# A change to a kernel

A Trainium2 kernel in Tile. Each change is traced through the code before it is run; then its result is given, and at the end why.

## The inputs

From the reference program:

~~~python
D_MODEL = 1024
BATCH = 1
SEQ = 1024
DEPTH = 1
CHUNK = 64
D_POOL = D_MODEL // 2
POOL_WINDOWS = (2, 4, 8, 16)
POOL_GROUPS = len(POOL_WINDOWS)
POOL_GC = D_POOL // POOL_GROUPS
D_MLSTM = D_MODEL // 2
N_HEADS = 4
HEAD_DIM = D_MLSTM // N_HEADS
CONV_K = 4
N_GROUPS = 4
EXPERTS_PER_GROUP = 8
N_EXPERTS = N_GROUPS * EXPERTS_PER_GROUP
TOP_K = 2
D_EXPERT = D_MODEL // 2
MOE_BLOCK = 128
EPS = 1e-6
SPLIT_SIZES = (D_POOL, D_MLSTM, D_MLSTM, D_MLSTM, D_MLSTM, N_HEADS, N_HEADS, D_MODEL, D_MODEL)
N_IN = sum(SPLIT_SIZES)
DEPTH_2 = 2
D_INNER = 2 * D_MODEL
N_BRANCH = 4
BRANCH_W = D_INNER // N_BRANCH
HGRN_HEADS = 4
RET_HEADS = 4
RET_DECAY_EXP0 = 5.0
ROPE_BASE = 10000.0
SSM_HEAD_DIM = 64
SSM_HEADS = BRANCH_W // SSM_HEAD_DIM
SSM_GROUPS = 2
SSM_STATE = 128
SSM_CONV = 4
SSM_CONV_CH = BRANCH_W + 2 * SSM_GROUPS * SSM_STATE
SSM_DT_MIN = 0.001
SSM_DT_MAX = 0.1
GLA_HEADS = 4
GLA_KEY_W = BRANCH_W // 2
GLA_LOWRANK = 16
GLA_GATE_TEMP = 16.0
def setup_inputs(seed=0):
    out = dict(first_inputs(seed))
    for name, value in second_inputs(seed + 1).items():
        if name != "x":
            out[name + "_2"] = value
    return out
def setup_inputs(seed=0):
    import zlib
    import numpy as np
    out = dict(_drawn_inputs(seed))
    spreads = {}
    factors = {'b_rg': 8.0, 'ssm_a_log_2': 3.661, 'ssm_d_2': 8.0, 'ssm_norm_g_2': 2.908}
    for name, (base, spread) in spreads.items():
        noise = np.random.default_rng([zlib.crc32(name.encode()), seed]).standard_normal(out[name].shape)
        drawn = base * np.exp(spread * noise) if base else spread * noise
        out[name] = jnp.asarray(drawn.astype(out[name].dtype))
    for name, factor in factors.items():
        out[name] = (out[name] * factor).astype(out[name].dtype)
    return out
~~~

## The kernel

This version passes the check below. Parts that the changes do not touch are left out, as marked.

~~~python
import numpy as np
import concourse.bass as bass
import concourse.tile as tile
from concourse import mybir
F32 = mybir.dt.float32
F32R = mybir.dt.float32r
BF16 = mybir.dt.bfloat16
I32 = mybir.dt.int32
AF = mybir.ActivationFunctionType
ALU = mybir.AluOpType
AX = mybir.AxisListType
PSUM = bass.MemoryType.PSUM
P = 128
T = 1024
D = 1024
NT = T // P
KD = D // P
EPS = 1e-6
NH = 4
# ... lines 20 to 26 left out
class Kernel:
# ... lines 28 to 30 left out
        self.ins = ins
        self.n = 0
        self.open = []
        self.ps = self.pool("ps", 4, space=PSUM)
        self.pt = self.pool("pt", 4, space=PSUM)
        self.const = self.pool("const", 1)
        self.wp = self.pool("wp", 2)
        c = ins["c_tri"]
        self.ident = self.const.tile([P, P], F32, name="ident")
# ... lines 40 to 44 left out
    def pool(self, name, bufs, **kw):
        cm = self.tc.tile_pool(name=name, bufs=bufs, reuse_waits="tile", **kw)
# ... lines 47 to 58 left out
    def uid(self, s):
        self.n += 1
        return f"{s}{self.n}"
    def split(self, raw, hi, lo, eng=None):
        nc = self.nc
        nc.scalar.activation(hi, raw, AF.Copy)
        (eng or nc.vector).tensor_tensor(lo, raw, f32(hi), op=ALU.subtract)
        return hi, lo
    def wslice(self, pieces, k, pool=None, tag="w", bufs=None):
        nc = self.nc
        cols = sum(p.shape[1] for p in pieces)
        sh = [P, k, cols]
        raw = self.wp.tile(sh, F32, name=self.uid("wr"), tag="w", bufs=8)
        c0 = 0
        for p in pieces:
            n = p.shape[1]
            nc.sync.dma_start(raw[:, :, c0:c0 + n], p.rearrange("(k p) c -> p k c", p=P))
            c0 += n
        pl, kw = (pool, {"tag": tag, "bufs": bufs}) if pool else (self.wp, {"tag": "w", "bufs": 8})
        hi = pl.tile(sh, F32R, name=self.uid("wh"), **kw)
        lo = pl.tile(sh, F32R, name=self.uid("wl"), **kw)
        return self.split(raw, hi, lo)
    def mm3(self, out, a, b, k0=0, k1=None, start=True, stop=True):
        nc = self.nc
        (ah, al), (bh, bl) = a, b
        n = k1 - k0
        for i, k in enumerate(range(k0, k1)):
            nc.tensor.matmul(out, lhsT=ah(k), rhs=bh(k), start=(start and i == 0), stop=False)
            nc.tensor.matmul(out, lhsT=ah(k), rhs=bl(k), start=False, stop=False)
            nc.tensor.matmul(out, lhsT=al(k), rhs=bh(k), start=False, stop=(stop and i == n - 1))
    def rows_to_cols(self, vecs, name):
        nc = self.nc
        tot = sum(int(v.shape[0]) // P for _, v in vecs)
        rows = self.const.tile([P, P], F32, name=name + "_r", tag="rows")
        r = 0
        out = {}
        cols = self.const.tile([P, tot], F32, name=name + "_c")
        assert tot <= P
        for key, v in vecs:
            n = int(v.shape[0]) // P
            nc.scalar.dma_start(rows[r:r + n, :], v.rearrange("(n p) -> n p", p=P))
            out[key] = cols[:, r:r + n]
            r += n
        pt = self.pt.tile([P, P], F32, name=self.uid("rc"), tag="pt")
# ... lines 103 to 113 stand in the diff
        V.tensor_tensor(u, u, t, op=ALU.mult)
        V.scalar_tensor_tensor(y, u, 1.875, y, op0=ALU.add, op1=ALU.mult)
        V.tensor_tensor(t, y, y, op=ALU.mult)
        V.scalar_tensor_tensor(t, t, -0.5, x, op0=ALU.mult, op1=ALU.mult)
        V.scalar_tensor_tensor(y, t, 1.5, y, op0=ALU.add, op1=ALU.mult)
    def rstd(self, out, ms, scale, tmp, eps=EPS):
        self.nc.vector.tensor_scalar(tmp, ms, scale, eps, op0=ALU.mult, op1=ALU.add)
        self.rsqrt(out, tmp)
    def mixer(self, x, x1_cb):
        nc, ins = self.nc, self.ins
# ... lines 124 to 128 left out
        xp = self.pool("mx_x", 2)
        hh = [hp.tile([P, KD, 512], F32R, name=f"hh{i}") for i in range(2)]
        hl = [hp.tile([P, KD, 512], F32R, name=f"hl{i}") for i in range(2)]
        for half in range(2):
            xn = []
            for i in range(0, 4, 2):
                ss, l, rs = (sm.tile([P, 2], F32, name=self.uid(nm), tag=nm, bufs=4) for nm in ("ss", "l", "rs"))
# ... lines 136 to 139 left out
                    sq = xp.tile([P, D], F32, name=self.uid("sq"), tag="sq", bufs=1)
# ... lines 141 to 157 left out
        def proj_fm(c0, nft, cb, ticks=2):
# ... lines 159 to 181 left out
        for half in range(2):
# ... lines 183 to 191 left out
        rcnt = up.tile([P, 4, 16], F32, name="rcnt")
# ... lines 193 to 257 left out
        rows = self.mlstm_rows(vp, sm, ifr)
# ... lines 259 to 264 left out
                    pend[nm, h] = vp.tile([P, 4 + T], F32, name=self.uid("cv"), tag="cv", bufs=2)
# ... lines 266 to 294 left out
            th = sp.tile([P, 512], F32, name=self.uid("th"), tag="th")
# ... lines 296 to 310 left out
            th = sp.tile([P, 512], F32, name=self.uid("th"), tag="th")
# ... lines 312 to 325 left out
        w_out = ins["w_out"][0]
        ws = [[self.wslice([w_out[q * 512:(q + 1) * 512, s * 256:(s + 1) * 256]], 4, pool=op, tag="wo", bufs=16) for q in range(2)] for s in range(4)]
# ... lines 328 to 347 left out
        nc, ins = self.nc, self.ins
# ... lines 349 to 354 left out
        pt = self.pt.tile([P, 512], F32, name=self.uid("ift"), tag="pt")
        for a in range(2):
            nc.tensor.transpose(pt[0:R32, a * P:(a + 1) * P], ifc[:, a * 4:a * 4 + 4].rearrange("p h c -> p (h c)"), self.ident)
        rows = vp.tile([P, 4 + T], F32, name=self.uid("rows"), tag="cv", bufs=2)
# ... lines 359 to 362 left out
        nc.scalar.activation(w, w, AF.Exp, scale=-1.0)
# ... lines 364 to 391 left out
        nc.scalar.activation(mloc, m, AF.Exp, scale=-1.0)
# ... lines 393 to 395 left out
        cols = vp.tile([P, 3, NH, NT], F32, name="cols")
        p3 = self.pt.tile([P, 512], F32, name=self.uid("ct"), tag="pt")
        for a, src in enumerate((iv, fv, mloc)):
# ... lines 399 to 406 left out
        rd, cols, ng = rows
# ... lines 408 to 410 left out
        for half in range(2):
# ... lines 412 to 462 left out
        nc.vector.tensor_tensor(nv, nv, mu.unsqueeze(2).to_broadcast([P, NT, P]), op=ALU.subtract)
        sq = vp.tile([P, 4 + T], F32, name=self.uid("nsq"), tag="cv", bufs=2)[:, 0:T].rearrange("p (c t) -> p c t", t=P)
        nc.scalar.activation(sq, nv, AF.Square)
        var = s8("var8")
        nc.vector.tensor_reduce(var, sq, axis=AX.X, op=ALU.add)
        nc.vector.tensor_tensor(var, var, r, op=ALU.mult)
        nc.vector.tensor_tensor(var, var, r, op=ALU.mult)
        rt, tmp = s8("rt8"), s8("tp8")
        self.rstd(rt, var, 1.0 / P, tmp)
        nc.vector.tensor_tensor(rt, rt, r, op=ALU.mult)
        nc.vector.tensor_tensor(sq, nv, rt.unsqueeze(2).to_broadcast([P, NT, P]), op=ALU.mult)
# ... lines 474 to 477 left out
        for half in range(2):
            hs = slice(half * 512, half * 512 + 512)
            pt = self.pt.tile([P, 512], F32, name=self.uid("th"), tag="pt")
# ... lines 481 to 487 left out
        nc, ins, tc = self.nc, self.ins, self.tc
# ... lines 489 to 507 left out
        ts = slice(i * P, (i + 1) * P)
# ... lines 509 to 525 left out
        ss, l, rs = c1("rss"), c1("rl"), c1("rrs")
        nc.scalar.activation(h, xt, AF.Square, accum_out=ss)
# ... lines 528 to 532 left out
        nc, ins, mo = self.nc, self.ins, self.mo
        rp = self.pool("route", 1, side="right")
        V = nc.vector
# ... lines 536 to 541 left out
        tri = tl("rtri", 2, P)
# ... lines 543 to 559 left out
        V.tensor_tensor(ex, gl, bc(gmx, 4), op=ALU.subtract)
        nc.scalar.activation(ex, ex, AF.Exp)
        sg = tl("sg", NT)
        V.tensor_reduce(sg, ex, axis=AX.X, op=ALU.add)
# ... lines 564 to 567 left out
        V.tensor_tensor(es, es, bc(m1, 8), op=ALU.subtract)
        V.scalar_tensor_tensor(e1, oh1, NEG, es, op0=ALU.mult, op1=ALU.add)
        m2, ix2, _ = first_max(e1, 8, "b")
# ... lines 571 to 574 left out
        V.tensor_tensor(ohe, io32, bc(ec, 32), op=ALU.is_equal)
# ... lines 576 to 578 left out
        pr = self.pt.tile([P, 512], F32, name=self.uid("rk"), tag="pt")
# ... lines 580 to 585 left out
        V.scalar_tensor_tensor(den, m2, 1.0, sg, op0=ALU.add, op1=ALU.mult)
# ... lines 587 to 590 left out
        V.tensor_tensor(gwl, gw2, f32(gwh), op=ALU.subtract)
# ... lines 592 to 596 left out
        V.tensor_scalar(ovi, ovi, 7, None, op0=ALU.arith_shift_right)
        V.tensor_scalar(ov, ovi, 0.0, None, op0=ALU.max)
        V.tensor_tensor_scan(ob, ones, ov, 0.0, op0=ALU.mult, op1=ALU.add)
        oe = tl("oe", 32)
        V.tensor_tensor(oe, ob, ov, op=ALU.subtract)
# ... lines 602 to 605 left out
        V.tensor_reduce(r, t3, axis=AX.X, op=ALU.add)
        t4 = tl("t4", 2, NT, 32)
        V.tensor_tensor(t4, ohe, oe.unsqueeze(1).unsqueeze(1).to_broadcast([P, 2, NT, 32]), op=ALU.mult)
        V.tensor_reduce(oo, t4, axis=AX.X, op=ALU.add)
        ri, q = ti("ri", 2, NT), tl("q", 2, NT)
        V.tensor_copy(ri, r)
        V.tensor_scalar(ri, ri, 7, None, op0=ALU.arith_shift_right)
        V.tensor_copy(q, ri)
        V.scalar_tensor_tensor(slot, q, -float(P), r, op0=ALU.mult, op1=ALU.add)
        V.tensor_scalar(big, q, 1.0, None, op0=ALU.min)
        V.tensor_tensor(q, q, oo, op=ALU.add)
        V.scalar_tensor_tensor(q, q, 31.0, ec, op0=ALU.add, op1=ALU.subtract)
        V.tensor_tensor(q, q, big, op=ALU.mult)
        V.tensor_tensor(blk, ec, q, op=ALU.add)
# ... lines 620 to 625 left out
                po = rp.tile([P, NT // 2, P], F32R, name=self.uid("po"), tag="po", bufs=4)
# ... lines 627 to 640 left out
        for n, (po, pb, c, sl) in enumerate(parts):
# ... lines 642 to 649 left out
        be = self.be = mo.tile([P, 16], F32, name="be")
        V.scalar_tensor_tensor(obz, ixf[:, 0:32], 0.0, ob, op0=ALU.mult, op1=ALU.add)
        V.tensor_tensor(cmp, obz.unsqueeze(1).to_broadcast([P, 16, 32]), bc(iot[:, 0:16], 32), op=ALU.is_le)
        V.tensor_reduce(be, cmp, axis=AX.X, op=ALU.add)
# ... lines 654 to 667 left out
    def expert_weights(self, e, parts, eng=None):
        nc, ins = self.nc, self.ins
        tiles = []
# ... lines 671 to 696 left out
                    self.gin = self.gp.tile([P, D], F32, name="gin")
# ... lines 698 to 717 left out
        for ps, w in ((pg, tiles[0:4]), (pu, tiles[4:8])):
# ... lines 719 to 722 left out
        th = ep.tile([P, 512], F32, name=self.uid("eth"), tag="eth", bufs=2)
        nc.scalar.activation(th, pg, AF.Tanh, scale=0.5)
# ... lines 725 to 838 left out
    def block2_begin(self):
        nc, ins, tc = self.nc, self.ins, self.tc
        self.xTd = tc.dram_tile([D, T], F32, name="xTd")
        self.yd = tc.dram_tile([2 * D, T], F32, name="yd")
        bp = self.bp = self.pool("b2", 1)
        self.order = (0, 3, 2, 1)
        self.hp2 = self.pool("b2h", 1)
    def block2_consts(self):
        nc, ins, bp = self.nc, self.ins, self.bp
# ... lines 848 to 854 stand in the diff
        nc.gpsimd.tensor_copy(self.trir, self.tril)
        self.rdec = ld("rdec", ins["c_rdec"])
        self.rq = ld("rqd", ins["c_rqd"])
        self.rk = ld("rkd", ins["c_rkd"])
# ... lines 859 to 862 left out
    def norm_fm(self, l, half, xT, pool):
        nc = self.nc
        m = self.mod[l]
        t2 = lambda nm, bufs=2: pool.tile([P, 512], F32, name=self.uid(nm), tag=nm, bufs=bufs)
        acc = t2("nacc")
        for k in range(KD):
            if k == 0:
                nc.scalar.activation(acc, xT[k], AF.Square)
            else:
                sq = t2("nsq")
# ... lines 873 to 888 left out
    def layer(self, l, last):
        nc, ins = self.nc, self.ins
        w_in, w_out = ins["w_in_2"][l], ins["w_out_2"][l]
        cc, m = self.cc2[l], self.mod[l]
        hh, hl = self.hh, self.hl
# ... lines 894 to 900 stand in the diff
        late = []
        def flush(n=1):
            for _ in range(min(n, len(late))):
                late.pop(0)()
        c4 = lambda ap: ap.rearrange("p (c t) -> p c t", t=P)
        cs = lambda c: slice(c * P, (c + 1) * P)
        def pbank(nm):
            return self.pt.tile([P, 512], F32, name=self.uid(nm), tag="pt")
        def fms(parts, hold=False):
            ws = [self.wslice([w_in[:, c0:c0 + P]], KD) for c0, _ in parts]
# ... lines 911 to 920 left out
        def tm(pieces, cb):
            n = sum(p.shape[1] for p in pieces)
            ws = [self.wslice([p[q * 512:(q + 1) * 512] for p in pieces], 4) for q in range(2)]
            for i in range(NT):
                half, t0 = divmod(i * P, 512)
                ts = slice(t0, t0 + P)
                ps = self.ps.tile([P, 512], F32, name=self.uid("pj"), tag="ps")
                for q in range(2):
                    wh, wl = ws[q]
                    self.mm3(ps[:, :n], (lambda k: hh[half][q * 4 + k][:, ts], lambda k: hl[half][q * 4 + k][:, ts]),
                             (lambda k: wh[:, k], lambda k: wl[:, k]), 0, 4, start=(q == 0), stop=(q == 1))
# ... lines 932 to 934 left out
        def silu2(dst, src):
            th = t5("sth", "t2")[:, 0:src.shape[-1]]
# ... lines 937 to 963 stand in the diff
            nc.scalar.activation(sq, po, AF.Square)
            nc.scalar.activation(on, po, AF.Copy)
            s4 = lambda nm: sp.tile([P, 4], F32, name=self.uid(nm), tag=nm, bufs=2)
            ms, tmp, rs = s4("oms"), s4("otm"), s4("ors")
            nc.vector.tensor_reduce(ms, c4(sq), axis=AX.X, op=ALU.add)
            self.rstd(rs, ms, 1.0 / P, tmp, eps)
            nc.vector.tensor_tensor(c4(on), c4(on), rs.unsqueeze(2).to_broadcast([P, 4, P]), op=ALU.mult)
            def rest():
# ... lines 972 to 978 stand in the diff
            S = t5("S")
            if half == 0:
                nc.gpsimd.memset(S[:, 0:P], 0.0)
            else:
                nc.gpsimd.tensor_copy(S[:, 0:P], S0)
            nxt = sp.tile([P, P], F32, name=self.uid("Sn"), tag="Sn", bufs=2) if half == 0 else None
            ps = pbank("st")
            for c in range(3 if half else 4):
                for p0, n, v in heads:
                    nc.tensor.matmul(ps[p0:p0 + n, cs(c)], lhsT=kt[:, c * P + p0:c * P + p0 + n], rhs=v[half][:, cs(c)], start=True, stop=True)
                dst = nxt if c == 3 else S[:, cs(c + 1)]
                nc.vector.scalar_tensor_tensor(dst, S[:, cs(c)], decay(c), ps[:, cs(c)], op0=ALU.mult, op1=ALU.add)
            return S, nxt
        def o_in(half, at, v):
            ps = pbank("oo")
            for c in range(4):
                nc.tensor.matmul(ps[:, cs(c)], lhsT=at[:, cs(c)], rhs=v[half][:, cs(c)], start=(c == 0), stop=False)
            return ps
        def o_from(ps, half, q, S):
            for c in range(4):
# ... lines 999 to 1004 stand in the diff
            bh = lambda ap: ap.unsqueeze(1).to_broadcast([P, nh] + list(ap.shape[1:]))
            for half in H2:
                for j, at in enumerate(ats):
                    ps = pbank("dg")
                    for c in range(4):
# ... lines 1010 to 1016 stand in the diff
                nj = 256 // B
                for half in H2:
                    ps = pbank("lv")
                    for c in range(4):
# ... lines 1021 to 1027 stand in the diff
                    pv = cur[half][:, 0:2 * nj].rearrange("p (j two) -> p j two", two=2)
                    kv = k[half].rearrange("p (j two b) -> p j two b", two=2, b=B)
                    bc = lambda ap: ap.unsqueeze(2).to_broadcast([P, nj, B])
                    for j in range(nh):
# ... lines 1032 to 1038 stand in the diff
            S0 = None
            for half in H2:
                ps = pbank("kt")
                for c in range(4):
                    nc.tensor.transpose(ps[:, cs(c)], k[half][:, cs(c)], self.ident)
                kt = t5("kt")
                nc.scalar.activation(kt, ps, AF.Copy)
                po = [o_in(half, at[half], v) for (_, _, v), at in zip(heads, ats)]
                S, S0 = states(half, S0, kt, heads, lambda c: cur[half][:, c:c + 1])
# ... lines 1048 to 1060 left out
        def hgrn():
            if l:
# ... lines 1063 to 1070 left out
                nc.vector.reciprocal(mx, mx)
                nc.vector.tensor_tensor(lb, mx, e1, op=ALU.mult)
# ... lines 1073 to 1084 stand in the diff
                    c = ch[:, h:h + 1] if l else 0.5
                    nc.vector.tensor_scalar(r, r, c, c, op0=ALU.mult, op1=ALU.add)
                    nc.vector.tensor_tensor(k_, k_, r, op=ALU.mult)
# ... lines 1088 to 1105 stand in the diff
            wg = bp.tile([16, 256], F32, name=self.uid("wgk"), tag="wgk")
            nc.scalar.dma_start(wg, ins["gla_w_gk2_2"][l])
            g2 = cols_scaled("gon", 0.5)
            def gates_f(pr, lrT):
                f = pair("f")
                for half in H2:
# ... lines 1112 to 1130 left out
                def q_cb(half, ps):
                    for j in range(2):
                        ch = slice(j * 64, j * 64 + 64)
                        nc.gpsimd.memset(q[half][64 - j * 64:128 - j * 64, j], 0.0)
                        nc.scalar.activation(q[half][ch, j], ps[ch], AF.Copy)
# ... lines 1136 to 1141 left out
        def retention():
            g2 = cols_scaled("ron", 0.5)
# ... lines 1144 to 1147 left out
            def rot_cb(dst):
                def cb(half, ps):
                    sw, d = t5("rsw", "t2"), dst[half]
                    nc.scalar.activation(sw[0:64], ps[64:128], AF.Copy)
                    nc.scalar.activation(sw[64:128], ps[0:64], AF.Copy)
                    nc.vector.tensor_tensor(d, ps, cos[half], op=ALU.mult)
                    nc.vector.tensor_tensor(sw, sw, sin[half], op=ALU.mult)
# ... lines 1155 to 1161 stand in the diff
                fm(2048 + h * P, rot_cb(q))
                fm(2560 + h * P, rot_cb(k))
                vf = v[h % 2]
                S0 = None
                for half in H2:
                    at, kt = t5("at"), t5("kt")
# ... lines 1168 to 1173 left out
                    po = o_in(half, at, vf)
                    nc.vector.tensor_tensor(c4(q[half]), c4(q[half]), self.rq[:, h].unsqueeze(1).to_broadcast([P, 4, P]), op=ALU.mult)
                    S, S0 = states(half, S0, kt, [(0, P, vf)], lambda c: self.rk[:, 4 + h:5 + h])
# ... lines 1177 to 1180 left out
        def ssd():
# ... lines 1182 to 1186 left out
            def steps():
# ... lines 1188 to 1216 left out
                nc.vector.tensor_scalar(dt, dt, 0.125, None, op0=ALU.mult)
# ... lines 1218 to 1228 stand in the diff
                    o = dst[half]
                    nc.scalar.activation(o, c[:, 0:512], AF.Identity, scale=cc["cw0"][:, j:j + 1], bias=cc["cb"][:, j:j + 1])
# ... lines 1231 to 1234 left out
            def norm(gr, half, xs, ms, rs, tmp):
                c0 = half * 4
# ... lines 1237 to 1240 left out
                def rest():
# ... lines 1242 to 1245 left out
                    for j, pt in enumerate(pts):
                        yo, r = xs[half * 2 + j], 8 + gr * 2 + j
                        nc.scalar.activation(yo, pt, AF.Copy, scale=cc["son"][:, gr * 2 + j:gr * 2 + j + 1])
                        nc.gpsimd.dma_start(self.yd[r * P:(r + 1) * P, hsl[half]], yo)
                late.append(rest)
            for gr in range(2):
                gs = slice(gr * 4, gr * 4 + 4)
                h4 = lambda ap: ap.rearrange("p (h d) -> p h d", d=64)
# ... lines 1254 to 1260 stand in the diff
                    silu2(zc(i), ps[:, 0:256])
                    if gr == 0:
                        nc.vector.tensor_copy(dt[:, i], ps[:, 256:264])
                pieces = [w_in[:, 4096 + gr * 256:4096 + (gr + 1) * 256]]
# ... lines 1265 to 1271 stand in the diff
                    o = pair("f")
                    conv(gr * 2 + j, o)
                    for half in H2:
                        pt = pbank("sxt")
                        for c in range(4):
                            nc.tensor.transpose(pt[:, cs(c)], o[half][:, cs(c)], self.ident)
# ... lines 1278 to 1280 left out
                S = None
                ms, rs, tmp = (bp.tile([P, NT], F32, name=self.uid(nm), tag=nm, bufs=2) for nm in ("sms", "srs", "stm"))
# ... lines 1283 to 1303 left out
                for c in range(NT):
# ... lines 1305 to 1316 left out
                    if c < NT - 1:
# ... lines 1318 to 1326 left out
                        S = S2
# ... lines 1328 to 1336 left out
        for b in self.order:
# ... lines 1338 to 1341 left out
        xp = self.pool("ly_x", 1, side="right")
        self.xp2 = xp
        if not last:
            self.h_begin()
        w_of = lambda ft: [self.wslice([w_out[q * D:(q + 1) * D, ft * P:(ft + 1) * P]], KD) for q in range(2)]
        korder = [0, 1, 2, 3, 12, 13, 14, 15, 8, 9, 10, 11, 4, 5, 6, 7]
        ys = [[], []]
        def y_rows(half, i):
            k = korder[2 * i]
            yr = self.wp.tile([P, 2, 512], F32, name=self.uid("yr"), tag="w", bufs=8)
            eng = nc.gpsimd if i == 7 and half == 0 else nc.sync
            eng.dma_start(yr, self.yd[k * P:(k + 2) * P, hsl[half]].rearrange("(k p) t -> p k t", p=P))
            for j in range(2):
                if half and i < 4:
                    yt = [yp.tile([P, 512], F32R, name=self.uid("y"), tag="y", bufs=16) for _ in range(2)]
# ... lines 1357 to 1359 left out
        for i in range(8):
            if i == 2:
                ws = w_of(0)
            y_rows(0, i)
        for half in range(2):
            xT = []
            for ft in range(KD):
                x = xp.tile([P, 512], F32, name=self.uid("xT"), tag="xT", bufs=14 if last else 12)
                nc.gpsimd.dma_start(x, self.xTd[ft * P:(ft + 1) * P, hsl[half]])
# ... lines 1369 to 1378 stand in the diff
                    y_rows(1, ft // 2)
# ... lines 1380 to 1400 stand in the diff
                    nc.tensor.transpose(pt[:, j * P:(j + 1) * P], xT[q * 4 + j][:, i * P:(i + 1) * P], self.ident)
                nc.scalar.activation(o[:, q * 512:q * 512 + 512], pt, AF.Square, accum_out=ss[:, q:q + 1])
                pts.append(pt)
            c1 = lambda nm: xp.tile([P, 1], F32, name=self.uid(nm), tag=nm, bufs=2)
            s1, l1, rs = c1("fs1"), c1("fl1"), c1("frs")
            nc.vector.tensor_tensor(s1, ss[:, 0:1], ss[:, 1:2], op=ALU.add)
            self.rstd(rs, s1, 1.0 / D, l1)
            for q in range(2):
                sl = slice(q * 512, q * 512 + 512)
                nc.vector.scalar_tensor_tensor(o[:, sl], pts[q], rs, self.fg[:, sl], op0=ALU.mult, op1=ALU.mult)
            r = (half * 4 + i) * P
            nc.sync.dma_start(self.out[r:r + P, :], o)
    def block2(self, x_in, out):
# ... lines 1414 to 1416 left out
        xp = self.pool("b2_x", 1, side="right")
        gin = self.gin
        m = self.mod[0]
# ... lines 1420 to 1432 stand in the diff
                for j in range(2):
                    x = xl[i + j]
                    xg = xp.tile([P, D], F32, name=self.uid("cg"), tag="cx", bufs=16)
                    nc.vector.tensor_tensor(xg, x, gin, op=ALU.mult)
                    nc.scalar.activation(x, x, AF.Square, accum_out=st[:, j:j + 1])
                    nc.scalar.activation(x, xg, AF.Square, accum_out=st[:, 2 + j:3 + j])
                    xs.append((x, xg))
# ... lines 1440 to 1446 stand in the diff
                    x2.append((xg, r[:, j:j + 1]))
            self.hh[half] = [self.htile() for _ in range(KD)]
            self.hl[half] = [self.htile() for _ in range(KD)]
            for k in range(KD):
# ... lines 1451 to 1462 left out
        for half, x2 in enumerate(x2s):
            for x, r in x2:
                nc.vector.tensor_scalar(x, x, r, None, op0=ALU.mult)
            for k in range(KD):
                pt = self.pt.tile([P, 512], F32, name=self.uid("xt"), tag="pt")
                for i in range(4):
                    nc.tensor.transpose(pt[:, i * P:(i + 1) * P], x2[i][0][:, k * P:(k + 1) * P], self.ident)
                x = xp.tile([P, 512], F32, name=self.uid("xT"), tag="xT", bufs=6)
                nc.scalar.activation(x, pt, AF.Copy)
                nc.gpsimd.dma_start(self.xTd[k * P:(k + 1) * P, half * 512:half * 512 + 512], x)
        self.close(xp, self.gp, self.mo)
# ... lines 1474 to 1480 stand in the diff
    tri[2] = s <= t
    tri[3] = s < t
# ... lines 1483 to 1493 stand in the diff
    rqd = np.zeros((P, 4, P), np.float32)
    rkd = np.zeros((P, 8), np.float32)
    for h in range(4):
        d = pos[None, :] - pos[:, None]
        rdec[:, h] = np.where(d >= 0, np.exp(lg[h] * np.maximum(d, 0)), 0.0) * P ** -0.5
        rqd[:, h] = np.exp(lg[h] * (pos + 1))[None, :]
        rkd[:, h] = np.exp(lg[h] * (P - 1 - pos)) * P ** -0.5
        rkd[:, 4 + h] = np.exp(lg[h] * P)
    inv = (np.float32(10000.0) ** (-np.arange(0, P, 2, dtype=np.float32) / np.float32(P))).astype(np.float32)
    ang = (np.arange(T, dtype=np.float32)[None, :] * inv[:, None]).astype(np.float32).astype(np.float64)
    rope = np.stack([np.concatenate([np.cos(ang)] * 2), np.concatenate([-np.sin(ang), np.sin(ang)])]).astype(np.float32)
    iota = np.zeros((2, P, P), np.float32)
    iota[0] = np.arange(P)[None, :]
    iota[1, :, 0:NT] = np.arange(P)[:, None] + P * np.arange(NT)[None, :] + 1
# ... lines 1508 to 1514 stand in the diff
        "norm_g_2", "w_in_2", "hgrn_lb_logits_2", "hgrn_onorm_g_2", "ret_onorm_g_2", "ssm_conv_w_2", "ssm_conv_b_2",
# ... lines 1516 to 1546 left out
~~~

## The check

Each version is built for the chip and then run in the instruction-level simulator with its race detector on. The run must end, and the outputs must be finite and agree with the reference within bounds. A version can fail by a data race, a semaphore race, a deadlock, NaN or inf, wrong values, a read of memory that it has not written, or a refusal by the build. The simulator fills memory that was never written with NaN and refuses most reads of bytes that still belong to an earlier tile. Tile gives a tile its slot at its first write; tiles of one tag take their slots in the order in which the code first writes them, while other ready work may be reordered; a deadlock over slots is found when the kernel is built.

## Change 1, to the kernel above

~~~diff
--- before.py
+++ after.py
@@ -103,11 +103,13 @@
         nc.tensor.transpose(pt[:, :tot], rows[:tot, :], self.ident[:tot, :tot])
         nc.vector.tensor_copy(cols, pt[:, :tot])
         return out
-    def rsqrt(self, y, x):
+    def rsqrt(self, y, x, eng=None):
         V = self.nc.vector
         n = int(np.prod(x.shape[1:]))
         t, u = (self.const.tile(list(x.shape), F32, name=self.uid("nwt"), tag=f"nwt{n}", bufs=2) for _ in range(2))
         V.tensor_scalar(y.bitcast(I32), x.bitcast(I32), -0.5, float(0x5F3759DF), op0=ALU.mult, op1=ALU.add)
+        if eng:
+            V = eng
         V.tensor_tensor(t, y, y, op=ALU.mult)
         V.tensor_tensor(t, t, x, op=ALU.mult)
         V.tensor_scalar(u, t, 0.375, -1.25, op0=ALU.mult, op1=ALU.add)
@@ -848,7 +850,9 @@
         self.onesm = bp.tile([P, P], F32, name="onesm")
         nc.vector.memset(self.onesm, 1.0)
         ld = lambda nm, src, dt=F32: (lambda t: (nc.sync.dma_start(t, src), t)[1])(bp.tile(list(src.shape), dt, name=nm))
-        self.mask = ld("vmask", ins["c_vmask"], I32)
+        pmask = ld("pmask", ins["c_pmask"], I32)
+        self.pmask = [pmask[:, i] for i in range(2)]
+        self.turn = ld("turn", ins["c_tri"][5])
         self.triu = ld("triu", ins["c_tri"][2])
         self.tril = ld("tril", ins["c_tri"][4])
         self.trir = bp.tile([P, P], F32R, name="trir")
@@ -894,7 +898,7 @@
         sp = self.pool("ly", 1)
         H2 = range(2)
         hsl = [slice(half * 512, half * 512 + 512) for half in H2]
-        bufs = {"q": 3, "k": 4, "f": 4, "gate": 6, "v": 8, "at": 4, "pr": 2, "kt": 2, "S": 3, "on": 3, "sq": 2, "t2": 4}
+        bufs = {"q": 3, "k": 2, "f": 2, "gate": 6, "v": 8, "at": 4, "pr": 1, "kt": 2, "S": 3, "on": 3, "sq": 2, "t2": 4}
         def t5(nm, tag=None, shape=None, dt=F32):
             tag = tag or nm
             return sp.tile(shape or [P, 512], dt, name=self.uid(nm), tag=tag, bufs=bufs[tag])
@@ -937,27 +941,38 @@
             nc.scalar.activation(th, src, AF.Tanh, scale=0.5)
             nc.vector.scalar_tensor_tensor(dst, th, 1.0, src, op0=ALU.add, op1=ALU.mult)
         def pair(nm):
+            if nm in ("q", "k", "f"):
+                t = t5(nm, shape=[P, 2, 512])
+                return [t[:, half] for half in H2]
             return [t5(nm) for _ in H2]
-        def q_pair():
-            q = t5("q", shape=[P, 2, 512])
-            return [q[:, half] for half in H2]
         def gate_cb(g):
             return lambda half, ps: silu2(g[half], ps)
         def gate_fm(c0, g=None, hold=False):
             g = g or pair("gate")
             fm(c0, gate_cb(g), hold)
             return g
-        def v_tm(c0, extra=None):
+        def v_tm(c0, extra=None, turn=False):
             vs = [pair("v") for _ in range(2)]
+            tmp = []
             def cb(i, ps):
                 half, c = divmod(i, 4)
+                if turn and half:
+                    if c % 2 == 0:
+                        tmp.append(t5("vt", "t2"))
+                    nc.scalar.activation(tmp[-1][:, (c % 2) * 256:(c % 2) * 256 + 256], ps[:, 0:256], AF.Copy)
+                    if c % 2:
+                        pt = pbank("vr")
+                        nc.tensor.matmul(pt, lhsT=self.turn, rhs=tmp[-1], start=True, stop=True)
+                        for j in range(2):
+                            nc.scalar.activation(c4(vs[j][1])[:, c - 1:c + 1], pt.rearrange("p (c j t) -> p c j t", c=2, j=2)[:, :, j], AF.Copy)
+                    return
                 for j in range(2):
                     nc.scalar.activation(c4(vs[j][half])[:, c], ps[:, j * P:(j + 1) * P], AF.Copy)
                 if extra:
                     extra[1](i, ps)
             tm([w_in[:, c0:c0 + 256]] + ([extra[0]] if extra else []), cb)
             return vs
-        def head_out(r, half, po, onorm, gate, eps):
+        def head_out(r, half, po, onorm, gate, eps, rev=False):
             if len(late) == 2:
                 flush()
             on, sq = t5("on"), t5("sq")
@@ -972,7 +987,7 @@
                 pt = pbank("ot")
                 for c in range(4):
                     nc.tensor.transpose(pt[:, cs(c)], on[:, cs(c)], self.ident)
-                nc.vector.scalar_tensor_tensor(gate, pt, onorm, gate, op0=ALU.mult, op1=ALU.mult)
+                nc.vector.scalar_tensor_tensor(c4(gate), c4(pt)[:, :, ::-1] if rev else c4(pt), onorm, c4(gate), op0=ALU.mult, op1=ALU.mult)
                 nc.gpsimd.dma_start(self.yd[r * P:(r + 1) * P, hsl[half]], gate)
             late.append(rest)
         def states(half, S0, kt, heads, decay):
@@ -999,6 +1014,54 @@
                 if half or c:
                     nc.tensor.matmul(ps[:, cs(c)], lhsT=q[:, cs(c)], rhs=S[:, cs(c)], start=False, stop=(c == 3))
             return ps
+        def paired_decay(q, k, f, v, out):
+            def cols(ap, off, *dims):
+                return bass.AP(ap.tensor, ap.offset + off, [ap.ap[0]] + [list(d) for d in dims])
+            at = [t5("at") for _ in H2]
+            for half in H2:
+                ps = pbank("dg")
+                for c in range(4):
+                    nc.tensor.matmul(ps[:, cs(c)], lhsT=k[:, half, cs(c)], rhs=q[:, half, cs(c)], start=True, stop=True)
+                nc.vector.tensor_tensor(c4(at[half]), c4(ps), self.ident.unsqueeze(1).to_broadcast([P, 4, P]), op=ALU.mult)
+                nc.vector.tensor_tensor(q[:, half], q[:, half], f[:, half], op=ALU.mult)
+            pr = t5("pr", shape=[P, 2, 516])
+            cur, L, off = f, 512, 0
+            for lv in range(7):
+                B = 1 << lv
+                nj = 256 // B
+                ps, kc = pbank("lv"), t5("kc", "kt")
+                nc.scalar.activation(kc.rearrange("p (j two b) -> p j two b", two=2, b=B), cols(k, 0, (2 * B, nj), (512 + B, 2), (1, B)), AF.Copy)
+                for c in range(4):
+                    nc.tensor.matmul(ps[:, cs(c)], lhsT=kc[:, cs(c)],
+                                     rhs=cols(q, c * P + B, (512 - B, 2), (2 * B, 64 // B), (1, B)), start=True, stop=True)
+                for half in H2:
+                    src = c4(ps)[:, :, half * 64:half * 64 + 64].rearrange("p c (j b) -> p c j b", b=B)
+                    dst = at[half].rearrange("p (c j two b) -> p c j two b", c=4, two=2, b=B)[:, :, :, 1 - half]
+                    if lv == 6:
+                        rows = slice(half * 64, half * 64 + 64)
+                        nc.scalar.activation(dst[rows], src[rows], AF.Copy)
+                    else:
+                        mk = self.pmask[half][:, 128 - 2 * 64 // B:128 - 64 // B]
+                        nc.vector.copy_predicated(dst, mk.unsqueeze(1).unsqueeze(3).to_broadcast([P, 4, 64 // B, B]), src)
+                qv = cols(q, B, (512 - B, 2), (2 * B, nj), (1, B))
+                kv = cols(k, 0, (512 + B, 2), (2 * B, nj), (1, B))
+                nc.vector.tensor_tensor(qv, qv, cols(cur, 0, (L + 1, 2), (2, nj), (0, B)), op=ALU.mult)
+                nc.vector.tensor_tensor(kv, kv, cols(cur, 1, (L - 1, 2), (2, nj), (0, B)), op=ALU.mult)
+                pv = cur[:, :, 0:2 * nj].rearrange("p h (j two) -> p h j two", two=2)
+                nxt = pr[:, :, off:off + nj]
+                nc.vector.tensor_tensor(nxt, pv[:, :, :, 0], pv[:, :, :, 1], op=ALU.mult)
+                cur, L = nxt, 516
+                off += nj
+            S0 = None
+            for half in H2:
+                ps = pbank("kt")
+                for c in range(4):
+                    nc.tensor.transpose(ps[:, cs(c)], k[:, half, cs(c)], self.ident)
+                kt = t5("kt")
+                nc.scalar.activation(kt, ps, AF.Copy)
+                po = o_in(half, at[half], v)
+                S, S0 = states(half, S0, kt, [(0, P, v)], lambda c: cur[:, half, c:c + 1])
+                out(half, o_from(po, half, q[:, half], S))
         def vector_decay(q, k, f, heads, out):
             nh = len(heads)
             ats = [pair("at") for _ in heads]
@@ -1010,7 +1073,7 @@
                         nc.tensor.matmul(ps[:, cs(c)], lhsT=k[half][:, cs(c)], rhs=q[half][:, j, cs(c)], start=True, stop=True)
                     nc.vector.tensor_tensor(c4(at[half]), c4(ps), self.ident.unsqueeze(1).to_broadcast([P, 4, P]), op=ALU.mult)
                 nc.vector.tensor_tensor(q[half], q[half], bh(f[half]), op=ALU.mult)
-            pr = [t5("pr", shape=[P, 516]) for _ in H2]
+            pr = t5("pr", shape=[P, 2, 516])
             cur, off = list(f), 0
             for lv in range(7):
                 B = 1 << lv
@@ -1021,7 +1084,7 @@
                         up = q[half][:, :, cs(c)].rearrange("p h (j two b) -> p h j two b", two=2, b=B)[:, :, :, 1]
                         nc.tensor.matmul(ps[:, c * nh * 64:(c + 1) * nh * 64], lhsT=k[half][:, cs(c)], rhs=up, start=True, stop=True)
                     src = ps[:, 0:nh * 256].rearrange("p (c h j b) -> p h c j b", c=4, h=nh, b=B)
-                    mk = self.mask[:, lv].rearrange("p (j b) -> p j b", b=B).unsqueeze(1).to_broadcast([P, 4, 64 // B, B])
+                    mk = self.pmask[0][:, 128 - 2 * 64 // B:128 - 64 // B].unsqueeze(1).unsqueeze(3).to_broadcast([P, 4, 64 // B, B])
                     for j, at in enumerate(ats):
                         dst = at[half].rearrange("p (c j two b) -> p c j two b", c=4, two=2, b=B)[:, :, :, 1]
                         nc.vector.copy_predicated(dst, mk, src[:, j])
@@ -1032,7 +1095,7 @@
                         qv = q[half][:, j].rearrange("p (j two b) -> p j two b", two=2, b=B)
                         nc.vector.tensor_tensor(qv[:, :, 1], qv[:, :, 1], bc(pv[:, :, 0]), op=ALU.mult)
                     nc.vector.tensor_tensor(kv[:, :, 0], kv[:, :, 0], bc(pv[:, :, 1]), op=ALU.mult)
-                    nxt = pr[half][:, off:off + nj]
+                    nxt = pr[:, half, off:off + nj]
                     nc.vector.tensor_tensor(nxt, pv[:, :, 0], pv[:, :, 1], op=ALU.mult)
                     cur[half] = nxt
                 off += nj
@@ -1073,12 +1136,14 @@
                 nc.vector.scalar_tensor_tensor(ch, mx, 0.5, e0, op0=ALU.mult, op1=ALU.mult)
             g2 = cols_scaled("hon", 0.5)
             for h in range(4):
-                q, f, k = q_pair(), pair("f"), pair("k")
+                q, f, k = (t5(nm, shape=[P, 2, 512]) for nm in ("q", "f", "k"))
+                order = lambda half, ps: c4(ps)[:, :, ::-1] if half else c4(ps)
                 def f_cb(half, ps):
-                    r, f_, k_ = t5("hr", "t2"), f[half], k[half]
-                    nc.scalar.activation(r, ps, AF.Abs)
-                    nc.scalar.activation(k_, ps, AF.Relu)
-                    nc.scalar.activation(f_, ps, AF.Relu, scale=-1.0)
+                    r, f_, k_ = t5("hr", "t2"), f[:, half], k[:, half]
+                    ps = order(half, ps)
+                    nc.scalar.activation(c4(r), ps, AF.Abs)
+                    nc.scalar.activation(c4(k_), ps, AF.Relu)
+                    nc.scalar.activation(c4(f_), ps, AF.Relu, scale=-1.0)
                     nc.scalar.activation(r, r, AF.Tanh, scale=0.5)
                     nc.scalar.activation(k_, k_, AF.Exp, scale=-1.0)
                     nc.scalar.activation(f_, f_, AF.Exp, scale=-1.0)
@@ -1088,18 +1153,22 @@
                     nc.vector.tensor_tensor(f_, f_, r, op=ALU.mult)
                     if l:
                         nc.vector.tensor_scalar(f_, f_, lb[:, h:h + 1], None, op0=ALU.add)
-                fq = [(512 + h * P, f_cb), (h * P, gate_cb(q))]
+                def q_cb(half, ps):
+                    th, ps = t5("sth", "t2"), order(half, ps)
+                    nc.scalar.activation(c4(th), ps, AF.Tanh, scale=0.5)
+                    nc.vector.scalar_tensor_tensor(c4(q[:, half]), c4(th), 1.0, ps, op0=ALU.add, op1=ALU.mult)
+                fq = [(512 + h * P, f_cb), (h * P, q_cb)]
                 if h == 0:
                     gate = pair("gate")
                     fms(fq + [(1536, gate_cb(gate))])
                 if h % 2 == 0:
-                    v = v_tm(1024 + h * P)
+                    v = v_tm(1024 + h * P, turn=True)
                 if h:
                     gate = gate_fm(1536 + h * P)
                     for part in fq:
                         fm(*part)
-                vector_decay([t.unsqueeze(1) for t in q], k, f, [(0, P, v[h % 2])],
-                             lambda j, half, po: head_out(h, half, po, g2[:, h:h + 1], gate[half], 4 * EPS))
+                paired_decay(q, k, f, v[h % 2],
+                             lambda half, po: head_out(h, half, po, g2[:, h:h + 1], gate[half], 4 * EPS, half == 1))
         def gla():
             bp = self.pool("lg", 1)
             lr = bp.tile([P, NT, 16], F32, name=self.uid("lr"), tag="lr")
@@ -1155,7 +1224,7 @@
                     nc.vector.tensor_tensor(d, d, sw, op=ALU.add)
                 return cb
             for h in range(4):
-                q, k = q_pair(), pair("k")
+                q, k = pair("q"), pair("k")
                 if h % 2 == 0:
                     v = v_tm(3072 + h * P)
                 gate = pair("gate") if h == 3 else gate_fm(3584 + h * P)
@@ -1218,11 +1287,11 @@
                 nc.vector.tensor_tensor(ee[:, 1], ee[:, 1], dt, op=ALU.mult)
                 nc.vector.tensor_scalar(dsk, dsk, 0.5, None, op0=ALU.mult)
             def conv(j, dst):
-                cv = {}
+                cv = t5("cv", "pr", [P, 2, 516])
                 def cb(half, ps):
-                    c = cv[half] = t5("cv", "pr", [P, 516])
+                    c = cv[:, half]
                     if half:
-                        nc.gpsimd.tensor_copy(c[:, 0:3], cv[0][:, 512:515])
+                        nc.gpsimd.tensor_copy(c[:, 0:3], cv[:, 0, 512:515])
                     else:
                         nc.gpsimd.memset(c[:, 0:3], 0.0)
                     nc.scalar.activation(c[:, 3:515], ps, AF.Copy)
@@ -1254,7 +1323,7 @@
                 bc4 = lambda ap: ap.unsqueeze(2).to_broadcast([P, 4, 64])
                 zs, xs = [t5("gate") for _ in range(2 if gr else 4)], [t5("v") for _ in range(4)]
                 if gr:
-                    zs += q_pair()
+                    zs += pair("q")
                 zc = lambda c: zs[c // 2][:, (c % 2) * 256:(c % 2) * 256 + 256]
                 xc = lambda c: xs[c // 2][:, (c % 2) * 256:(c % 2) * 256 + 256]
                 def zcb(i, ps):
@@ -1265,7 +1334,7 @@
                 tm(pieces + ([w_in[:, 5632:5640]] if gr == 0 else []), zcb)
                 if gr == 0:
                     steps()
-                bT, cT = q_pair(), pair("k")
+                bT, cT = pair("q"), pair("k")
                 conv(4 + gr, bT)
                 conv(6 + gr, cT)
                 for j in range(2):
@@ -1369,10 +1438,14 @@
                 if ft or half:
                     ws = w_of(ft)
                 ps = self.ps.tile([P, 512], F32, name=self.uid("pj"), tag="ps")
-                self.mm3(ps, (lambda i: ws[korder[i] // 8][0][:, korder[i] % 8], lambda i: ws[korder[i] // 8][1][:, korder[i] % 8]),
-                         (lambda i: ys[half][i][0], lambda i: ys[half][i][1]), 0, 16)
-                nc.vector.scalar_tensor_tensor(x, ps, m[:, 16 + ft:17 + ft], x, op0=ALU.mult, op1=ALU.add)
                 xT.append(x)
+                tail = last and half and ft == KD - 1
+                for ts in (slice(0, 256), slice(256, 512)) if tail else (slice(0, 512),):
+                    self.mm3(ps[:, ts], (lambda i: ws[korder[i] // 8][0][:, korder[i] % 8], lambda i: ws[korder[i] // 8][1][:, korder[i] % 8]),
+                             (lambda i: ys[half][i][0][:, ts], lambda i: ys[half][i][1][:, ts]), 0, 16)
+                    nc.vector.scalar_tensor_tensor(x[:, ts], ps[:, ts], m[:, 16 + ft:17 + ft], x[:, ts], op0=ALU.mult, op1=ALU.add)
+                    if tail:
+                        self.final(half, xT, range(ts.start // P, ts.stop // P))
                 if not last:
                     nc.gpsimd.dma_start(self.xTd[ft * P:(ft + 1) * P, hsl[half]], x)
                 if half == 0 and ft % 2:
@@ -1380,21 +1453,21 @@
             if half == 0:
                 for i in range(4, 8):
                     y_rows(1, i)
-            if last:
-                self.final(half, xT)
-            else:
+            if last and half == 0:
+                self.final(half, xT, range(4))
+            elif not last:
                 self.norm_fm(l + 1, half, xT, xp)
         self.close(xp, yp)
-    def final(self, half, xT):
+    def final(self, half, xT, tiles):
         nc = self.nc
         xp = self.xp2
         if half == 0:
             self.fg = xp.tile([P, D], F32, name="fg")
             nc.scalar.dma_start(self.fg, self.ins["final_g_2"].to_broadcast([P, D]))
-        for i in range(4):
+        for i in tiles:
             pts = []
-            ss = xp.tile([P, 2], F32, name=self.uid("fss"), tag="fss", bufs=2)
-            o = xp.tile([P, D], F32, name=self.uid("fo"), tag="fo", bufs=2)
+            ss = xp.tile([P, 2], F32, name=self.uid("fss"), tag="fss", bufs=4)
+            o = xp.tile([P, D], F32, name=self.uid("fo"), tag="fo", bufs=4)
             for q in range(2):
                 pt = self.pt.tile([P, 512], F32, name=self.uid("ft"), tag="pt")
                 for j in range(4):
@@ -1420,13 +1493,13 @@
         x2s = []
         for half in range(2):
             x2, xn, xl = [], [], []
+            if half:
+                self.block2_consts()
             for i in range(4):
                 x = xp.tile([P, D], F32, name=self.uid("cx"), tag="cx", bufs=16)
                 r0 = (half * 4 + i) * P
                 nc.sync.dma_start(x, x_in[r0:r0 + P, :])
                 xl.append(x)
-            if half == 1:
-                self.block2_consts()
             for i in range(0, 4, 2):
                 st, r = (xp.tile([P, 4], F32, name=self.uid(nm), tag=nm, bufs=4) for nm in ("st", "sr"))
                 xs = []
@@ -1440,7 +1513,7 @@
                 nc.vector.tensor_scalar(st[:, 0:2], st[:, 0:2], 1.0 / D, EPS, op0=ALU.mult, op1=ALU.add)
                 nc.vector.tensor_scalar(st[:, 2:4], st[:, 2:4], 1.0 / D, None, op0=ALU.mult)
                 nc.vector.scalar_tensor_tensor(st[:, 2:4], st[:, 0:2], EPS, st[:, 2:4], op0=ALU.mult, op1=ALU.add)
-                self.rsqrt(r, st)
+                self.rsqrt(r, st, nc.gpsimd)
                 for j, (x, xg) in enumerate(xs):
                     nc.vector.tensor_scalar(x, xg, r[:, 2 + j:3 + j], None, op0=ALU.mult)
                     xn.append(x)
@@ -1474,7 +1547,7 @@
         self.layer(0, False)
         self.layer(1, True)
 def constants():
-    tri = np.zeros((5, P, P), np.float32)
+    tri = np.zeros((6, P, P), np.float32)
     s, t = np.arange(P)[:, None], np.arange(P)[None, :]
     tri[0] = np.eye(P)
     tri[1] = np.where(s <= t, 0.0, NEG)
@@ -1483,11 +1556,13 @@
     tri[4] = s > t
     reset = np.ones((P, T), np.float32)
     reset[:, ::P] = 0.0
-    vmask = np.zeros((P, 7, 64), np.int32)
+    tri[5] = np.eye(P)[::-1]
+    pmask = np.zeros((P, 2, P), np.int32)
     for lv in range(7):
-        B = 1 << lv
-        for j in range(64 // B):
-            vmask[2 * B * j:2 * B * j + B, lv, j * B:(j + 1) * B] = 1
+        B, n = 1 << lv, 64 >> lv
+        for j in range(n):
+            for i in range(2):
+                pmask[(2 * j + i) * B:(2 * j + i + 1) * B, i, P - 2 * n + j] = 1
     pos = np.arange(P, dtype=np.float64)
     lg = np.log1p(-np.exp2(-(5.0 + np.arange(4, dtype=np.float64))))
     rdec = np.zeros((P, 4, P), np.float32)
@@ -1508,7 +1583,7 @@
     rcnt = np.zeros((P, 4, 16), np.float32)
     for g, w in enumerate((2, 4, 8, 16)):
         rcnt[:, g] = 1.0 / np.minimum(np.arange(16) + 1, w)
-    return {"c_tri": tri, "c_reset": reset, "c_rcnt": rcnt, "c_iota": iota, "c_vmask": vmask,
+    return {"c_tri": tri, "c_reset": reset, "c_rcnt": rcnt, "c_iota": iota, "c_pmask": pmask,
             "c_rdec": rdec, "c_rqd": rqd, "c_rkd": rkd, "c_rope": rope}
 _INS = ["x", "g_mix", "w_in", "b_if", "conv_q", "conv_k", "g_head", "w_pool", "pool_scale", "w_br_a", "w_br_b", "w_out",
         "g_ffn", "w_rg", "b_rg", "w_re", "b_re", "w_e_gate", "w_e_up", "w_e_down", "g_final", "c_2", "w_ada_2", "b_ada_2",
~~~

### Trace

1. The hunks in diff order, without judgement.
 - `rsqrt` gains `eng`: the first instruction stays on VectorE, the rest may move.
 - Constants: `vmask` [P,7,64] becomes `pmask` [P,2,128]; `turn` is `c_tri[5]`.
 - `bufs`: k 4→2, f 4→2, pr 2→1, each with tiles twice as large; `pair` gives two views of one [P,2,512] tile for q, k and f.
 - `v_tm` gains `turn`, which uses tag "t2" and a PSUM bank "vr".
 - `head_out` gains `rev`.
 - `paired_decay` is new; `vector_decay` takes one `pr` tile and the new mask.
 - `hgrn` reverses half 1 within chunks.
 - `conv` uses one cv tile of [P,2,516].
 - The last output tile is split in two; `final` takes `tiles`; fss and fo go 2→4.
 - `block2_consts` moves ahead of the x loads of half 1; `rsqrt` there gets `nc.gpsimd`.

2. `rsqrt` with GpSimd. The operands are `st`, `r`, `t`, `u`, all [P,4] in SBUF, so the ban on PSUM for GpSimd is not touched. The integer seed on VectorE writes y, and GpSimd reads y afterwards: a cross-engine dependency on tiles, which Tile tracks. Successive GpSimd ops work on the same partitions, so each Q7 core reads only its own 16. Is `scalar_tensor_tensor` legal on GpSimd? The Trainium skill does not say; it names `TENSOR_TENSOR` there and no such refusal. This stays a small open risk.

3. Masks. For level lv, n = 64>>lv, and pmask fills columns P-2n+j. The reader slices `128 - 2 * 64 // B:128 - 64 // B`, that is 128-2n to 128-n. lv 0: 0..63; lv 1: 64..95; lv 6: column 126. No overlap, and each slice has n columns. Broadcast to [P,4,n,B], mask 0 marks rows of block 2j for column j, as vmask did. The old values are reproduced for `vector_decay`.

4. Tag counts. A k, f or q pair now takes one slot of 4 KiB. k: 2×4096 against 4×2048; f likewise; pr: 4128 against 2×2064. Before padding, the spaces are equal. With pr at one slot, the next head's first pr write waits for the previous head's `decay` reads, which come earlier in the code and do not need the next pr. `late` closures do not touch pr. In `conv` the half-1 copy reads `cv[:, 0, 512:515]` of the same tile, and 3:515 of half 0 was written by the copy from `ps`. No cycle appears.

5. `v_tm` with turn. Half 1: i=4 (c=0) allocates tmp and writes columns 0:256; i=5 (c=1) writes 256:512, so all 512 columns exist before the matmul. Out[p] = tmp[127-p], because `tri[5]` is the reversed identity. `pt` viewed (c j t) with 2,2,128 and index j gives [P,2,128], written to chunks c-1:c+1: 0:2, then 2:4. Every chunk of vs[j][1] is written once. lhsT and rhs are both F32, and `turn` is loaded in `block2_consts` before the layers.

6. Reversal of q, k and f. `order` gives `c4(ps)[:, :, ::-1]` for half 1 and the outputs go through `c4`, so shapes are [P,4,128] on both sides. `q_cb` has one PSUM input only. Position t' = 127-t in each chunk, the same as v rows after turn. Does the slicer take a step of -1? The printed lines do not show it; the Trainium skill allows step ±1 in VectorE patterns.

7. `paired_decay`, level 0, B=1, nj=256. kc reads k at 2j + h·513: half 0 even positions, half 1 odd positions, written to (j, two=h). Thus each key sits at its natural row. rhs starts at cP+1, half step 511: half 0 odd, half 1 even queries; 2·64·1 = 128 columns, filling `cs(c)`. A half-1 query at even t' is the later time, and its key at odd t' the earlier: causal.

8. Placement. `dst` takes index 1-half: half 0 two=1, half 1 two=0, matching the queries. `pmask[1]` marks rows of block 2j+1, where half-1 keys lie. At level 6, rows 0:64 for half 0 and 64:128 for half 1 are copied whole: the same rows that the mask would choose. Starts 0 and 64 are quadrant starts. `at` was fully written by the identity product first.

9. Scaling. qv multiplies by cur at (L+1)·h + 2j: half 0 even block, half 1 odd block, the earlier in time each way. kv multiplies by 1 + (L-1)·h + 2j: half 0 odd, half 1 at L, its even block, the later in time. At level 0 cur is f with L=512; later it is pr with L=516, the true half stride of [P,2,516]. Offsets: 256+128+64+32+16+8+4 = 508, below 516. Middle, lv 3: B=8, nj=32, 2·nj=64, the length that lv 2 wrote. Largest q or k index: 512+B+2B(nj-1)+B-1 = 1023. In bounds.

10. Order inside a level: kc and the matmul come before the qv and kv updates in the code, and the hand-built APs carry `ap.tensor`. Would Tile miss them? They name the same tensor, on which tracking rests; nothing printed shows a different handling.

11. State and output. After level 6, cur is [P,2,4], and `cur[:, half, c:c+1]` is the chunk product. kt and v share the reversed row order, so the sum over rows is unchanged. Output rows are reversed; after transposition `c4(pt)[:, :, ::-1]` restores order for half 1 before the gate, which is natural. Retention passes no rev.

12. PSUM groups. The level matmuls each start and stop on separate columns, so a later start clearing the bank's bits harms nothing. In the tail, columns 0:256 finish all 16 k before 256:512 start; VectorE's read of the first part shares the bank with PE writes, but Tile serialises same-bank pairs within a tensor. `final` for 0:256 reads tiles 0,1, the columns just updated in the last xT; then 2,3.

13. `final` for half 0 still runs first and sets `self.fg`. fo grows by 8 KiB and fss, padded to 32 B a slot, by 64 B; whether all the pools fit cannot be told from the printed lines. xT is appended before its update, yet read only afterwards.

14. Moved consts: loads into a one-buffer pool opened earlier; the x loads behind them on the sync queue feed nothing that the consts wait for. `self.mask` and `q_pair` have no remaining printed uses; omitted lines are not judged.

15. No fault was found. The riskiest new access is the half-stride pattern in `paired_decay`, closed by `cur, L = nxt, 516` together with `pr = t5("pr", shape=[P, 2, 516])`. The remaining doubt is a build refusal over the GpSimd op, the negative step or space. The forecast is a pass.

Verdict before the run: it passes the check (chance of passing: 80 in 100).

### Result

The version was refused by the build.

~~~text
ValueError: I-12789: Engine Pool is invalid for TensorScalarPtr instruction. Must be DVE. A scalar_tensor_tensor runs only on the Vector engine (DVE), and the compiler refuses the program. Use nc.vector.scalar_tensor_tensor
  line 1619, in kernel: build(tc, ins, out)
  line 1603, in build: K.block2(K.x1d, out[0])
  line 1516, in block2: self.rsqrt(r, st, nc.gpsimd)
  line 117, in rsqrt: V.scalar_tensor_tensor(y, u, 1.875, y, op0=ALU.add, op1=ALU.mult)
~~~

## Trying a fix

The build refuses `scalar_tensor_tensor` on engine Pool, a doubt that step 2 raised but left open. Line 1516 passes `nc.gpsimd` as `eng`; `if eng: V = eng` then rebinds `V`, so `V.scalar_tensor_tensor(y, u, 1.875, y, ...)` at line 117 is issued there. The message calls it a TensorScalarPtr instruction that only DVE runs. The two `tensor_tensor` and the `tensor_scalar` between the rebinding and line 117 were accepted. The same slip stands in the calls with -0.5 and 1.5. The change to line 1516 sets it off. A repair must express all three products in accepted operations. Mending `rsqrt` keeps the Newton steps on GpSimd and leaves other callers on the fused VectorE form.

~~~diff
--- before.py
+++ after.py
@@ -111,12 +111,18 @@
         if eng:
             V = eng
+        def fused(out, a, s, b, op0):
+            if eng:
+                V.tensor_scalar(a, a, s, None, op0=op0)
+                V.tensor_tensor(out, a, b, op=ALU.mult)
+            else:
+                V.scalar_tensor_tensor(out, a, s, b, op0=op0, op1=ALU.mult)
         V.tensor_tensor(t, y, y, op=ALU.mult)
         V.tensor_tensor(t, t, x, op=ALU.mult)
         V.tensor_scalar(u, t, 0.375, -1.25, op0=ALU.mult, op1=ALU.add)
         V.tensor_tensor(u, u, t, op=ALU.mult)
-        V.scalar_tensor_tensor(y, u, 1.875, y, op0=ALU.add, op1=ALU.mult)
+        fused(y, u, 1.875, y, ALU.add)
         V.tensor_tensor(t, y, y, op=ALU.mult)
-        V.scalar_tensor_tensor(t, t, -0.5, x, op0=ALU.mult, op1=ALU.mult)
-        V.scalar_tensor_tensor(y, t, 1.5, y, op0=ALU.add, op1=ALU.mult)
+        fused(t, t, -0.5, x, ALU.mult)
+        fused(y, t, 1.5, y, ALU.add)
     def rstd(self, out, ms, scale, tmp, eps=EPS):
         self.nc.vector.tensor_scalar(tmp, ms, scale, eps, op0=ALU.mult, op1=ALU.add)
~~~

With `eng` set, only `tensor_scalar` and `tensor_tensor` reach GpSimd. The scalar step overwrites `u` or `t` in place, and neither old value is needed again, so the arithmetic is unchanged and no tile is added. A one-operation `tensor_scalar` with `None` on GpSimd is the small new risk. The refusal came before the layers were built, so the reversed views, the hand-built patterns and the larger `fo` tiles may still hide a fault. A pass is more likely than not. Chance of passing: 82 in 100.

The patched version passed the check.

The pass confirms that GpSimd accepts the split operations, the single-operation `tensor_scalar` included; the patched version was not run on a chip. The patch cures the fault for the check, adds no ordering between engines, and gives up only the fused form where `eng` is set. The cause miscounts: between `V = eng` and the refused call stand three `tensor_tensor` calls, the last being `V.tensor_tensor(u, u, t, op=ALU.mult)`, not two.

## Why change 1 failed

The deciding rule comes from the build's message: `scalar_tensor_tensor` belongs to the Vector engine alone. It concerns the engine only; shapes, memory and ordering play no part. In the earlier passing kernel the same lines were protected by `V = self.nc.vector`, which nothing reassigned. `rstd` still passes no engine, so its calls stay within the rule.

On a chip. The build refuses this version, so no program exists and nothing reaches a chip.

The trace in hindsight. Step 2 stood on the failing call and let it go. It asked "Is `scalar_tensor_tensor` legal on GpSimd?", found no refusal in what it consulted, and carried on with only "a small open risk". Step 15 named "a build refusal over the GpSimd op" as a doubt but forecast a pass at 80.

Every other such call in the printed kernel, outside the switched `rsqrt`, is written `nc.vector.` or through a `V` bound to the Vector engine, while the GpSimd compute calls printed before the change are `memset` and `tensor_copy`. `split` also offers an engine, but only for `tensor_tensor`. None of this proves the refusal; it showed that the operation on Pool was untried in the printed lines, which deserved a much lower chance.

Step 6's doubt about `[:, :, ::-1]` and step 15's about space were left open by the first build, which stopped in `block2` before the layers. The patched version keeps those lines and passes the check, so neither led to a refusal.

To carry over. When a helper gains an engine argument, list every instruction issued after the switch and check each by name on the new engine; `scalar_tensor_tensor` is accepted only on the Vector engine, so when a helper containing it moves to GpSimd, that instruction must either stay on the Vector engine or be split into operations that GpSimd accepts.
